# A change to a kernel

A Trainium2 kernel in raw Bass. Each change is traced through the code before it is run; then its result is given, and at the end why.

## The inputs

From the reference program:

~~~python
D_MODEL = 1024
BATCH = 1
SEQ = 512
DEPTH = 2
CHUNK = 64
N_MIXERS = 4
RMS_EPS = 1e-6
A_HEADS = 16
A_HEAD_DIM = D_MODEL // A_HEADS
A_WIDTH = A_HEADS * A_HEAD_DIM
A_LEFT_CHUNKS = 8
A_BAND = (A_LEFT_CHUNKS + 1) * CHUNK
A_MAX_REL = 256
A_REL_SIZE = (CHUNK - 1) + A_MAX_REL + 1
SG_FF = 6 * D_MODEL
SG_HALF = SG_FF // 2
SG_GROUPS = 8
SG_WINDOW = 128
GLA_HEADS = 4
GLA_KEY_WIDTH = D_MODEL // 2
GLA_VALUE_WIDTH = D_MODEL
GLA_DK = GLA_KEY_WIDTH // GLA_HEADS
GLA_DV = GLA_VALUE_WIDTH // GLA_HEADS
GLA_GATE_RANK = 16
GLA_TAU = 16.0
GLA_IN_WIDTH = 2 * GLA_KEY_WIDTH + 2 * GLA_VALUE_WIDTH + GLA_GATE_RANK
SB_HEADS = 16
SB_HEAD_DIM = D_MODEL // SB_HEADS
SB_WIDTH = SB_HEADS * SB_HEAD_DIM
SB_BLOCK = 128
FFN_HIDDEN = 4 * D_MODEL
DEPTH_2 = 1
ATTN_WIDTH = 512
N_HEADS = 8
HEAD_DIM = 64
N_KV_GROUPS = 2
HEADS_PER_GROUP = N_HEADS // N_KV_GROUPS
KV_WIDTH = N_KV_GROUPS * HEAD_DIM
CMP_LEN = 32
CMP_STRIDE = 16
CMP_HIDDEN = 256
SEL_BLOCK = 64
SEL_TOPN = 16
def setup_inputs(seed=0):
    out = dict(first_inputs(seed))
    for name, value in second_inputs(seed + 1).items():
        if name != "x":
            out[name + "_2"] = value
    return out
def setup_inputs(seed=0):
    import zlib
    import numpy as np
    out = dict(_drawn_inputs(seed))
    spreads = {}
    factors = {'norm_mix': 3.529,
     'a_q_gain': 8.0,
     'a_k_gain': 8.0,
     'a_rel_bias': 3.118,
     'b_v_gain': 6.637,
     'b_b_s': 5.618,
     'b_ada_2': 8.0,
     'norm_g_2': 8.0,
     'q_norm_g_2': 8.0,
     'k_cmp_norm_g_2': 21.679,
     'k_slc_norm_g_2': 8.0,
     'k_win_norm_g_2': 8.0,
     'cmp_pos_k_2': 8.0,
     'cmp_pos_v_2': 8.0,
     'cmp_w1_k_2': 6.278,
     'cmp_w2_k_2': 6.613,
     'ssm_a_re_2': 64.0,
     'ssm_a_im_2': 64.0,
     'ssm_log_dt_2': 64.0,
     'ssm_b_re_2': 64.0,
     'ssm_b_im_2': 64.0,
     'ssm_c_re_2': 64.0,
     'ssm_c_im_2': 64.0,
     'glu_w_2': 3.521,
     'glu_b_2': 200.0}
    for name, (base, spread) in spreads.items():
        noise = np.random.default_rng([zlib.crc32(name.encode()), seed]).standard_normal(out[name].shape)
        drawn = base * np.exp(spread * noise) if base else spread * noise
        out[name] = __import__('jax').numpy.asarray(drawn.astype(out[name].dtype))
    for name, factor in factors.items():
        out[name] = (out[name] * factor).astype(out[name].dtype)
    return out
~~~

## The kernel

This version passes the check below. Parts that the changes do not touch are left out, as marked.

~~~python
import concourse.bass as bass
from concourse import mybir
from concourse.alu_op_type import AluOpType as ALU
from contextlib import ExitStack
import math
F32 = mybir.dt.float32
F32R = mybir.dt.float32r
ACT = mybir.ActivationFunctionType
AX = mybir.AxisListType
P = 128
T = 512
D = 1024
KT = D // P
TT = T // P
SLAB = 2048
# ... lines 16 to 26 left out
S_FFN0 = S_AOUT + N_AOUT
S_BV = S_FFN0 + N_FFN
S_BUO = S_BV + N_BV
S_FFN1 = S_BUO + N_BUO
# ... lines 31 to 42 stand in the diff
ADA2_TILES = 24
N_ADA = 2 * ADA_TILES + ADA2_TILES
ADA_FIRST = 12
ADA_QKV = 16
A_HEADS, HD = 16, 64
SG_HALF, SG_GROUPS = 3072, 8
H_HEADS, H_GROUPS, N_BR = 8, 2, 3
CMP_N, CMP_PAD = 31, 32
G_ALL, CH, ST, L = 32, 16, 64, 8
NCH = T // L
GB = 8
# ... lines 54 to 56 left out
def program(nc, I, out):
    ctx = ExitStack()
    with ctx:
        sems = {}
        def sem(name):
            if name not in sems:
                sems[name] = ctx.enter_context(nc.semaphore(name))
            return sems[name]
        def sb(name, shape, dt=F32):
            return ctx.enter_context(nc.sbuf_tensor(name, shape, dt))
        ARENA = nc.sbuf_base + 31 & ~31
        placed = [0]
        def at(name, offset, shape, dt=F32):
# ... lines 70 to 72 left out
        def seq(name, shape, dt=F32):
# ... lines 74 to 79 left out
        h_hi = seq("h_hi", [P, KT, T], F32R)
        h_lo = seq("h_lo", [P, KT, T], F32R)
        w_raw = seq("w_raw", [P, 2, SLAB])
        w_hi = seq("w_hi", [P, SLAB], F32R), seq("w_hi1", [P, SLAB], F32R)
        w_lo = seq("w_lo", [P, SLAB], F32R), seq("w_lo1", [P, SLAB], F32R)
# ... lines 85 to 91 left out
        eps = seq("eps", [P, 1])
# ... lines 93 to 105 left out
        pre = at("pre", 18 * K, [P, KT, T])
# ... lines 107 to 112 left out
        a_v = at("a_v", 32 * K, [P, TT, D])
# ... lines 114 to 127 left out
        za = at("za", 0, [P, 4, T])
        zs = at("zs", 8 * K, [P, 4, T])
        uT = at("uT", 16 * K, [P, 4, T])
        hq = at("hq", 24 * K, [P, 4, T])
        hqr = at("hqr", 32 * K, [P, 4, T])
        hk = at("hk", 40 * K, [P, 2, T])
# ... lines 134 to 145 left out
        crT = at("crT", 72 * K, [P, 2, T])
        bl_hi = at("bl_hi", 76 * K, [P, 16, 2 * CMP_PAD], F32R)
        bl_lo = at("bl_lo", 80 * K, [P, 16, 2 * CMP_PAD], F32R)
        bl = at("bl", 84 * K, [P, 16, 2 * CMP_PAD])
# ... lines 150 to 164 left out
        posT = seq("posT", [P, 2, 32])
        w2c = seq("w2c", [P, 2, 2, HD])
        hdn = seq("hdn", [P, 2, 2, 2 * CMP_PAD])
# ... lines 168 to 170 left out
        kst = seq("kst", [CMP_PAD, 4])
# ... lines 172 to 181 left out
        U = at("U", 24 * K, [NCH, G_ALL, L * CH])
        UT = at("UT", 40 * K, [P, G_ALL, NCH])
# ... lines 184 to 213 left out
        ps = [ctx.enter_context(nc.psum_tensor(f"ps{b}", [P, 512], F32)) for b in range(8)]
        block = ctx.enter_context(nc.Block())
        class Count:
            def __init__(self):
                self.at, self.turn, self.reg = {}, {}, None
# ... lines 219 to 221 left out
            def add(self, name, n=1):
                self.at[name] = self.at.get(name, 0) + n
                return self(name)
            def base(self, name):
                return self.at.get(name, 0)
# ... lines 227 to 233 left out
                    self.at[name] = before.get(name, 0) + turns * turn.get(name, 0)
                self.reg, self.turn = None, {}
        def ps_of(c):
            return ps[c.base("bank") % 8]
# ... lines 238 to 247 stand in the diff
                sp.dma_start(tile[:], I[name]).then_inc(sem("consts_in"), 16)
            q = ADA_FIRST // 4
            for i in range(4):
                sp.dma_start(ada_first[:, q * i:q * (i + 1), :], I["ada"][q * i:q * (i + 1)].rearrange("k p d -> p k d"))\
                  .then_inc(sem(f"first_in{i}"), 16)
            for s in range(2):
                sp.dma_start(w_raw[:, s, :], I["slabs"][s]).then_inc(sem(f"raw_in{s}"), 16)
            with sp.Fori(1, N_SLABS // 2) as i:
                for s in range(2):
                    sp.wait_ge(sem("lo_done"), i * 2 + (s - 1))
                    sp.dma_start(w_raw[:, s, :], I["slabs"][i * 2 + s]).then_inc(sem(f"raw_in{s}"), 16)
# ... lines 259 to 263 left out
        def _(gp):
            for s in range(2):
                gp.dma_start(cond[:, s, :], I["c"][s:s + 1, :].to_broadcast([P, D])).then_inc(sem("c_in"), 16)
            gp.memset(ones[:], 1.0).then_inc(sem("ones_set"), 1)
            gp.memset(eps[:], EPS).then_inc(sem("ones_set"), 1)
            def ada(k0, k1):
                for k in range(k0, k1):
                    if k >= ADA_FIRST + 2:
# ... lines 272 to 278 stand in the diff
                        gp.wait_ge(sem("s_done"), TT * (h - 2))
                    gp.dma_start(a_bias[:, h % 3, :], I["a_bias"][h]).then_inc(sem(f"bias_in{h % 3}"), 16)
                if h >= 2:
                    ada(16 + ADA_QKV + h - 2, 16 + ADA_QKV + h - 1)
            with gp.Fori(0, ADA_TILES // 2) as i:
                for s in range(2):
                    gp.wait_ge(sem("ada_used"), i * 2 + (ADA_TILES + s - 1))
                    gp.dma_start(ada_raw[:, s, :], I["ada"][i * 2 + (ADA_TILES + s)]).then_inc(sem(f"ada_in{s}"), 16)
            gp.wait_ge(sem("slab_used"), S_BV)
            gp.dma_start(b_ws[:], I["b_ws"]).then_inc(sem("bws_in"), 16)
            gp.dma_start(b_bs[:], I["b_bs"][0:1].to_broadcast([P, SG_GROUPS, P])).then_inc(sem("bws_in"), 16)
            with gp.Fori(0, ADA2_TILES // 2) as i:
                for s in range(2):
                    gp.wait_ge(sem("ada_used"), i * 2 + (2 * ADA_TILES + s - 1))
                    gp.dma_start(ada_raw[:, s, :], I["ada"][i * 2 + (2 * ADA_TILES + s)]).then_inc(sem(f"ada_in{s}"), 16)
# ... lines 294 to 310 left out
        def _(pe):
# ... lines 312 to 318 left out
            def three(o, w, x, start, stop, weights_move=False):
                for n, (a, b) in enumerate(((0, 0), (0, 1), (1, 0))):
                    l, r = (x[a], w[b]) if weights_move else (w[a], x[b])
                    last = mm(o, l, r, start=start and n == 0, stop=stop and n == 2)
                return last
            def slab_t(x, nk=KT, tiles=2, ready=None, first=True, final=True, after=None, banks=None, n=T):
                s = c.base("slab") % 2
                wait(pe, "lo_done", c("slab", 1))
                for m in range(tiles):
                    b = banks[m] if banks else bank()
                    for k in range(nk):
                        if ready and m == 0:
                            pe.wait_ge(sem(ready[0]), c(ready[1], k + 1))
                        if x is H and c.reg is None:
                            h_ready(k)
                        cols = slice((k * tiles + m) * P, (k * tiles + m + 1) * P)
                        last = three(b[:, 0:n], (w_hi[s][:, cols], w_lo[s][:, cols]), (x[0](k), x[1](k)),
                                     first and k == 0, final and k == nk - 1)
                    last.then_inc(sem("slab_used" if m == tiles - 1 else "acc_full"), 1)
                    if after:
                        after(m)
                if ready:
                    c.add(ready[1], nk)
                c.add("slab")
# ... lines 343 to 358 left out
                            last.then_inc(sem("slab_used"), 1)
                        elif half:
                            last.then_inc(sem("acc_full"), 1)
                    c.add("slab")
            def sums(k):
# ... lines 364 to 367 left out
                for t in range(TT):
                    last = mm(norm_bank[0][:, t:t + 1], sq_x[:, k % 2, t * P:(t + 1) * P], ones[:, 0:1], start=k == 0 and t == 0,
# ... lines 370 to 372 left out
            def spread():
                pe.wait_ge(sem("ndiag"), TT * c("norm"))
                b = bank()
                for t in range(TT):
                    last = mm(b[:, t * P:(t + 1) * P], ones[:], diag[:, t, :], start=True, stop=True)
# ... lines 378 to 394 left out
            def transposes(src, signal, parts=P):
                b, col = bank(), 0
                for a in src:
                    w = a.shape[0]
                    last = nc.tensor.transpose(b[0:a.shape[-1], col:col + w], a, ident[0:w, 0:w])
                    col += w
                last.then_inc(sem(signal), 1)
            def attention(units, score, value, pre, extra=lambda s: None):
                U = len(units)
                for s in range(U + 4):
# ... lines 405 to 410 left out
                    if 0 <= u < U:
# ... lines 412 to 416 left out
                        for j in range(0, n, P):
                            w = min(P, n)
                            last = nc.tensor.transpose(b[0:w, j:j + P], pt[:, u % 4, j:j + w], ident[:])
                        last.then_inc(sem(pre + "t_full"), 1)
                    u = s - 4
                    if 0 <= u < U:
                        pe.wait_ge(sem(pre + "pt_ready"), u + 1)
                        if u >= 2:
                            pe.wait_ge(sem(pre + "o_done"), u - 1)
                        n = score(units[u])[2]
                        pt, nb = (a_pt if pre == "" else h_pt), max(1, n // P)
                        for j in range(nb):
                            w = min(P, n)
# ... lines 430 to 435 stand in the diff
                    slab_t(H)
                for s in range(4):
                    slab_t(hid, ready=("hid_lo_done", "hid") if s == 0 else None)
                for _ in c.loop(pe, QUARTERS - 2, turn):
                    for _ in range(4):
                        slab_t(H)
                    for s in range(4):
                        slab_t(hid, ready=("hid_lo_done", "hid") if s == 0 else None)
                for _ in range(4):
                    slab_t(H)
                down_and_sums(hid, ready=("hid_lo_done", "hid"))
# ... lines 447 to 457 left out
                        transposes([a_qn[:, p % 2, t, b * P:(b + 1) * P] for t in range(TT)], "xp_full")
            pe.wait_ge(sem("acc_free"), c("bank"))
            def score_a(u):
# ... lines 461 to 467 stand in the diff
            pe.wait_ge(sem("xo_lo"), KT)
            down_and_sums(H)
            ffn()
            for _ in range(6):
                panel_natural()
            pe.wait_ge(sem("bws_masked"), 1)
            for ch in range(CHUNKS):
                for s in range(4):
                    def mix(m):
# ... lines 477 to 480 left out
                        for t in range(TT):
                            last = mm(b[:, t * P:(t + 1) * P], b_v[:, t, gm * P:(gm + 1) * P], b_ws[:, gm // 3, :], start=True, stop=True)
                        last.then_inc(sem("mix_full"), 1)
# ... lines 484 to 493 left out
            b = bank()
            for t in range(TT):
                for k in range(KT):
# ... lines 497 to 504 stand in the diff
            for i in range(4):
                transposes([h_qr[:, t, i * P:(i + 1) * P] for t in range(TT)], "hx_full")
            pe.wait_ge(sem("hk_done"), 1)
            for i in range(2):
                transposes([h_kr[:, t, i * P:(i + 1) * P] for t in range(TT)], "hx_full")
            for kind in range(2):
                pe.wait_ge(sem("bl_done"), kind + 1)
                bs = [bank(), bank()]
# ... lines 513 to 518 stand in the diff
                for g in range(H_GROUPS):
                    for m in range(2):
                        col = (kind * 2 + g) * HD
# ... lines 522 to 527 stand in the diff
            def score_h(u):
                i, g, it, br = u
                r, ts = slice(HD * g, HD * g + HD), slice(it * P, (it + 1) * P)
                if br == 0:
                    return hq[r, i, ts], kcT[r, :], CMP_PAD
                return hqr[r, i, ts], hk[r, br - 1, 0:P * (it + 1)], P * (it + 1)
# ... lines 534 to 540 stand in the diff
            pe.wait_ge(sem("hx_done"), 4)
            for ct in range(4):
                for jj in range(2):
                    transposes([uT[:, ct, :].rearrange("p (n j) -> p j n", j=L)[:, 4 * jj + j, :] for j in range(4)], "u_full")
# ... lines 545 to 548 left out
            for blk in range(NBLK):
# ... lines 550 to 553 left out
                for q in range(2):
                    b = bank()
                    for g in range(4):
                        last = mm(b[0:CH, g * P:(g + 1) * P], bbo[:, 4 * q + g, :], Hc[:, 4 * q + g, 0:L * CH], start=True, stop=True)
                    last.then_inc(sem("kt_full"), 1)
                pe.wait_ge(sem("gt_done"), 2 * (blk + 1))
                for q in range(2):
                    b = bank()
                    for g in range(GB):
                        last = mm(b[:, g * NCH:(g + 1) * NCH], Gt[:, g, q * P:(q + 1) * P], UT[:, blk * GB + g, :], start=True, stop=True)
# ... lines 564 to 567 left out
                for g in range(GB):
# ... lines 569 to 571 left out
                    last = mm(o1, Hs[:, g, CH:], t_b[:, g, 0:NCH - 1], start=False, stop=True)
# ... lines 573 to 586 left out
        def _(act):
            c = Count()
            A = nc.scalar.activation
            def split():
                n = c.base("split")
                if c.reg is None and n >= N_SLABS:
                    return
                s = n % 2
                act.wait_ge(sem(f"raw_in{s}"), (c("split", -s) if c.reg is None else c("split", -s)) * 8 + 16)
                wait(act, "slab_used", c("split", -1))
                A(w_hi[s][:], w_raw[:, s, :], ACT.Copy).then_inc(sem("hi_done"), 1)
                c.add("split")
            def full(m, tiles=2):
                if m == tiles - 1:
                    act.wait_ge(sem("slab_used"), c("slab", 1))
                else:
                    act.wait_ge(sem("acc_full"), c.add("full"))
                b = ps_of(c)
                c.add("bank")
                return b
            def skip_t(tiles=2):
                split()
                c.add("full", tiles - 1)
                c.add("bank", tiles)
                c.add("slab")
            def natural(use):
                split()
                c.add("slab")
                split()
                for t in range(TT):
                    use(t, full(t, TT)) if use else (c.add("bank"), c.add("full", t < TT - 1))
                c.add("slab")
# ... lines 619 to 635 left out
            def norm(shift):
# ... lines 637 to 639 left out
                A(stat[:, 0:TT], b[:, 0:TT], ACT.Sqrt, bias=eps[:], scale=1.0 / D).then_inc(sem("nstd"), 1)
                c.add("bank", 2)
                for k in range(KT):
                    if k < KT - 1:
                        act.wait_ge(sem("npre"), (KT - 1) * (n - 1) + k + 1)
# ... lines 645 to 654 stand in the diff
                        w = min(P, n)
                        act.wait_ge(sem(pre + "t_full"), u + 1)
                        if u >= 3:
                            act.wait_ge(sem(pre + "o_full"), u - 2)
                        A(PT[0:w, u % 3, 0:max(P, n)], ps[3 + u % 2][0:w, 0:max(P, n)], ACT.Copy).then_inc(sem(pre + "pt_ready"), 1)
                    if s < U:
                        n = width(units[s])
                        act.wait_ge(sem(pre + "s_done"), s + 1)
                        if s >= 4:
                            act.wait_ge(sem(pre + "t_full"), s - 3)
                        if s >= 8:
                            act.wait_ge(sem(pre + "inv_done"), s - 7)
                        A(Pm[:, s % 4, 0:n], S[:, s % 3, 0:n], ACT.Exp, bias=neg_max[:, s % 8:s % 8 + 1], scale=-1.0,
                          accum_out=row_sum[:, s % 8:s % 8 + 1]).then_inc(sem(pre + "p_ready"), 1)
            def ffn():
                turn = dict(slab=8, split=8, bank=16, full=8)
                for part in range(3):
                    for _ in (c.loop(act, QUARTERS - 2, turn) if part == 1 else range(1)):
                        for s in range(4):
                            split()
                            for m in range(2):
                                g = 2 * s + m
                                b = full(m)
                                A(relu[:, g % 2, :], b[:], ACT.Relu).then_inc(sem("relu_done"), 1)
                                if g:
                                    high(g - 1, 1)
                            c.add("slab")
                        high(KT - 1, 0)
                        if part < 2:
                            for s in range(4):
                                skip_t()
                        else:
                            down_and_squares()
            def high(g, behind):
                act.wait_ge(sem("acc_free"), c("bank", -behind))
# ... lines 690 to 699 left out
            for kind, p in A_WALK:
                if kind == "p":
                    def square_a(t, b):
                        wait(act, "a_red", p)
                        A(a_sq[:, t, :], b[:], ACT.Square).then_inc(sem("a_sq_done"), 1)
                    natural(square_a)
                    act.wait_ge(sem("a_red"), p + 1)
                    A(rstd[:], stat[:], ACT.Sqrt, bias=eps[:], scale=1.0 / HD).then_inc(sem("a_std"), 1)
                elif kind == "v":
# ... lines 709 to 715 stand in the diff
                c.add("bank")
            down_and_squares()
            norm(24)
            ffn()
            norm(48)
            for p in range(6):
                natural(lambda t, b: A(b_v[:, t, p * 512:(p + 1) * 512], b[:], ACT.Gelu).then_inc(sem("bv_done"), 1))
            act.wait_ge(sem("v_red"), 1)
            A(stat[:, 0:TT], stat[:, 0:TT], ACT.Sqrt, bias=eps[:], scale=1.0 / SG_HALF).then_inc(sem("v_std"), 1)
# ... lines 725 to 732 left out
                        act.wait_ge(sem("acc_free"), c("bank"))
# ... lines 734 to 747 left out
            A(rstd[:], stat[:], ACT.Sqrt, bias=eps[:], scale=1.0 / HD).then_inc(sem("h_std"), 1)
# ... lines 749 to 751 left out
            natural(square_k)
            act.wait_ge(sem("h_red"), 2)
            A(rstd[:, 0:16], stat[:, 0:16], ACT.Sqrt, bias=eps[:], scale=1.0 / HD).then_inc(sem("h_std"), 1)
# ... lines 755 to 779 stand in the diff
                c.add("bank")
            A(par["dt"][:], par["dt"][:], ACT.Exp).then_inc(sem("dt_done"), 1)
            act.wait_ge(sem("ang_done"), 1)
            A(par["r1"][:], par["xr"][:], ACT.Exp).then_inc(sem("trig_done"), 1)
            A(par["r8"][:], par["xr"][:], ACT.Exp, scale=float(L)).then_inc(sem("trig_done"), 1)
            A(par["sn"][:], par["th"][:], ACT.Sin).then_inc(sem("trig_done"), 1)
            A(par["h2"][:], par["th"][:], ACT.Sin, scale=0.5).then_inc(sem("trig_done"), 1)
            act.wait_ge(sem("yn_done"), 8)
            A(ynat[:], ynat[:], ACT.Gelu_apprx_tanh).then_inc(sem("yn_gelu"), 1)
            c.add("bank", 8 + 4 + NBLK * 7 + 8)
            for ct in range(4):
                act.wait_ge(sem("yt_done"), ct + 1)
                A(y_hi[:, ct, :], yT[:, ct, :], ACT.Copy).then_inc(sem("y_hi_done"), 1)
# ... lines 793 to 797 left out
                    act.wait_ge(sem("acc_free"), c("bank", -2))
# ... lines 799 to 805 left out
        def _(dve):
            c = Count()
            V = nc.vector
            tt, ts_, stt, cp = V.tensor_tensor, V.tensor_scalar, V.scalar_tensor_tensor, V.tensor_copy
            def step(ins, *more):
                for i in (ins, *more):
                    i.then_inc(sem("dve_step"), 1)
                    c.add("step")
                dve.wait_ge(sem("dve_step"), c("step"))
            def split():
                n = c.base("split")
                if c.reg is None and n >= N_SLABS:
                    return
                s = n % 2
                dve.wait_ge(sem("hi_done"), c("split", 1))
                tt(w_lo[s][:], w_raw[:, s, :], w_hi[s][:].bitcast(F32), ALU.subtract).then_inc(sem("lo_done"), 1)
                c.add("split")
            def full(m, tiles=2):
                if m == tiles - 1:
                    dve.wait_ge(sem("slab_used"), c("slab", 1))
                else:
                    dve.wait_ge(sem("acc_full"), c.add("full"))
                b = ps_of(c)
                c.add("bank")
                return b
            def free(ins, n=1):
                ins.then_inc(sem("acc_free"), n)
            def freed():
                dve.wait_ge(sem("acc_free"), c("bank"))
            def ada(n, which):
                for _ in range(n):
                    o, s = c.base("ada") - ada_base[0], c.base("ada") % 2
                    first = c.reg is None and c.base("ada") < ADA_FIRST
                    if first:
                        dve.wait_ge(sem(f"first_in{c.base('ada') * 4 // ADA_FIRST}"), 16)
                    else:
                        dve.wait_ge(sem(f"ada_in{s}"), c("ada", -s - ADA_FIRST) * 8 + 16)
                    w = ada_first[:, c.base("ada"), :] if first else ada_raw[:, s, :]
                    V.tensor_tensor_reduce(out=w, in0=w, in1=cond[:, which, :], scale=1.0, scalar=0.0, op0=ALU.mult, op1=ALU.add,
                                           accum_out=mod_s[:, o:o + 1]).then_inc(sem("ada_used"), 1)
                    c.add("ada")
# ... lines 847 to 865 left out
            def natural(use):
                split()
                c.add("slab")
                split()
                for t in range(TT):
                    use(t, full(t, TT))
                c.add("slab")
            def norm(i, shift):
# ... lines 874 to 878 left out
                for t in range(TT):
                    ts_(diag[:, t, :], ident[:], rstd[:, t:t + 1], None, ALU.mult).then_inc(sem("ndiag"), 1)
# ... lines 881 to 883 left out
                for k in range(KT):
                    ins = stt(pre[:, k, :], xT[:, k, :], mod_a[:, k:k + 1], b[:], ALU.mult, ALU.mult)
                    if k < KT - 1:
                        ins.then_inc(sem("npre"), 1)
                    else:
                        free(ins)
                for k in range(KT):
# ... lines 891 to 897 stand in the diff
                    if s < U:
                        n = width(units[s])
                        dve.wait_ge(sem(pre + "s_full"), s + 1)
                        if s >= 3:
                            dve.wait_ge(sem(pre + "p_ready"), s - 2)
# ... lines 903 to 909 stand in the diff
                        V.reciprocal(row_inv[:, u % 8:u % 8 + 1], row_sum[:, u % 8:u % 8 + 1]).then_inc(sem(pre + "inv_done"), 1)
                        dve.wait_ge(sem(pre + "inv_done"), u + 1)
                        combine(u, units[u])
            def ffn(g, tiles, which):
                turn = dict(slab=8, split=8, bank=16, full=8, hid=KT, ada=tiles, mod=1)
                share = [(tiles * (s + 1)) // 8 - tiles * s // 8 for s in range(8)]
                for part in range(3):
                    ada_base[0] = c.base("ada")
                    for _ in (c.loop(dve, QUARTERS - 2, turn) if part == 1 else range(1)):
                        quarter(g, share, which, part == 2)
# ... lines 920 to 948 left out
            for kind, p in A_WALK:
                if kind == "p":
# ... lines 951 to 953 left out
                    V.tensor_reduce(stat[:], a_sq[:].rearrange("p t (h d) -> p (t h) d", d=HD), AX.X, ALU.add).then_inc(sem("a_red"), 1)
                    dve.wait_ge(sem("a_std"), p + 1)
                    step(V.reciprocal(stat[:], rstd[:]))
                    for t in range(TT):
                        free(tt(a_qn[:, p % 2, t, :].rearrange("p (h d) -> p h d", d=HD), banks[t][:].rearrange("p (h d) -> p h d", d=HD),
                                stat[:, 8 * t:8 * t + 8].unsqueeze(2).to_broadcast([P, 8, HD]), ALU.mult))
                    freed()
                    V.engine_nop().then_inc(sem("qn_done"), 1)
# ... lines 962 to 968 stand in the diff
                        o = (a_qT if p < 2 else a_kT)[:, 4 * (p % 2) + i, :]
                        free(ts_(o, ps_of(c)[:], aqk_g[:, p // 2:p // 2 + 1], HD ** -0.5 if p < 2 else 1.0, ALU.mult, ALU.mult))
                        c.add("bank")
            ada_put()
            def mask_a(u):
# ... lines 974 to 977 left out
            def combine_a(u, unit):
                h, it = unit
                dve.wait_ge(sem("o_full"), u + 1)
                ts_(a_o[:, it, h * HD:(h + 1) * HD], ps[5 + u % 2][:, 0:HD], row_inv[:, u % 8:u % 8 + 1], None, ALU.mult).then_inc(sem("o_done"), 1)
                if it == 1:
# ... lines 983 to 989 stand in the diff
                dve.wait_ge(sem("xo_lo"), i + 1)
                free(V.engine_nop())
                c.add("bank")
# ... lines 993 to 997 left out
            V.memset(b_ws[HD:P, :, 0:HD], 0.0).then_inc(sem("bws_masked"), 1)
# ... lines 999 to 1076 left out
            rope(h_kn, h_kr, 4, "hk_done")
            dve.wait_ge(sem("gates_full"), 1)
            b = ps_of(c)
            c.add("bank")
# ... lines 1081 to 1133 stand in the diff
            step(cp(kcn[:], b[0:CMP_PAD, 0:2 * HD].rearrange("n (g d) -> n g d", d=HD)),
                 cp(vc[:], b[0:CMP_PAD, 2 * HD:4 * HD].rearrange("n (g d) -> n g d", d=HD)))
            free(tt(kcsq[:], kcn[:], kcn[:], ALU.mult))
            freed()
            V.tensor_reduce(kst[:, 0:2], kcsq[:], AX.X, ALU.add).then_inc(sem("kc_red"), 1)
            dve.wait_ge(sem("kc_std"), 1)
# ... lines 1140 to 1145 stand in the diff
            dve.wait_ge(sem("gts_done"), 1)
            def mask_h(u):
                i, g, it, br = u
                return h_cmask[:, it, :] if br == 0 else h_mask[:, P * (TT - 1 - it):T]
            def combine_h(u, unit):
# ... lines 1151 to 1156 left out
                o, p_ = h_o[:, it, hp * HD:(hp + 1) * HD], ps[5 + u % 2][:, 0:HD]
                if br == 0:
                    ins = ts_(o, p_, w, None, ALU.mult)
                else:
# ... lines 1161 to 1167 stand in the diff
                dve.wait_ge(sem("hxo_full"), i + 1)
                tt(h_pt[:, i % 2, :], ps_of(c)[:], za[:, i, :], ALU.mult).then_inc(sem("hxo_gated"), 1)
                dve.wait_ge(sem("hxo_hi"), i + 1)
                tt(h_lo[:, i, :], h_pt[:, i % 2, :], h_hi[:, i, :].bitcast(F32), ALU.subtract).then_inc(sem("hx_done"), 1)
# ... lines 1172 to 1215 left out
            for q in range(8):
                dve.wait_ge(sem("u_full"), q + 1)
                ct, jj = q // 2, q % 2
                src = ps_of(c)[0:NCH, :].rearrange("n (j g c) -> n j g c", j=4, g=8)
                for j in range(4):
                    ins = cp(U[:, 8 * ct:8 * ct + 8, (4 * jj + j) * CH:(4 * jj + j + 1) * CH], src[:, j, :, :])
# ... lines 1222 to 1316 left out
            for q in range(8):
# ... lines 1318 to 1320 left out
                for g in range(4):
                    ins = cp(dst[:, 4 * q + g, :, :], src[:, g, :, :])
# ... lines 1323 to 1359 left out
def kernel(**inputs):
# ... lines 1361 to 1365 left out
    def natural(w):
        K, N = w.shape
        return w.reshape(K // 512, 4, 128, N // 512, 512).transpose(3, 0, 2, 1, 4).reshape(-1, 128, SLAB)
    def transposed(w):
        K, N = w.shape
        return w.reshape(8, 128, N // 256, 256).transpose(2, 1, 0, 3).reshape(-1, 128, SLAB)
    def down(w, parts):
        return [transposed(x) for x in np.split(w, parts, axis=0)]
    def ffn(l):
        up = np.split(transposed(a["ffn_w1"][l]), QUARTERS)
        return [x for pair in zip(up, down(a["ffn_w2"][l], QUARTERS)) for x in pair]
# ... lines 1377 to 1381 left out
    cols = np.cumsum([0, 512] + [128] * 6 + [512, 24, 512, 512])
    q, kcr, vcr, ksl, vsl, kwn, vwn, z_a, g_br, u, z_s = (w[:, cols[i]:cols[i + 1]] for i in range(11))
    heads = lambda m, n: m.reshape(m.shape[0], 8, n)[:, order].reshape(m.shape[0], 8 * n)
# ... lines 1385 to 1395 stand in the diff
    A = {"slabs": slabs, "ada": np.concatenate([ada(a["ada_w"][0]), ada(a["ada_w"][1]), ada(a["w_ada_2"][0])]),
         "xT": a["x"][0].T.reshape(KT, 128, T).transpose(1, 0, 2), "ident": np.eye(128),
         "norm_g": np.stack([col(a["norm_mix"][0]), col(a["norm_ffn"][0]), col(a["norm_mix"][1]), col(a["norm_ffn"][1]),
                             col(a["norm_g_2"][0])], 1),
         "mod_b": np.concatenate([col(a["ada_b"][0]), col(a["ada_b"][1]), col(a["b_ada_2"][0])], 1),
         "aqk_g": np.stack([np.tile(a["a_q_gain"][0], 2), np.tile(a["a_k_gain"][0], 2)], 1),
         "bv_g": col(a["b_v_gain"][0]), "c": np.concatenate([a["c"], a["c_2"]])}
    p, y = np.arange(128)[:, None], np.arange(T)[None, :]
    bias = a["a_rel_bias"][0][:, np.clip(p - y + 384, -63, 256) + 63]
# ... lines 1405 to 1409 left out
    tiles = lambda m: m.reshape(TT, 128, -1).transpose(1, 0, 2)
# ... lines 1411 to 1419 left out
    ks, kw = a["k_slc_norm_g_2"][0], a["k_win_norm_g_2"][0]
# ... lines 1421 to 1423 left out
    A["posT"] = np.tile(np.stack([a["cmp_pos_k_2"][0].T, a["cmp_pos_v_2"][0].T], 1), (2, 1, 1))
    A["w2c"] = np.stack([a[f"cmp_w2_{x}_2"][0].reshape(2, 128, 64).transpose(1, 0, 2) for x in "kv"], 1)
    A["glu_b"] = col(a["glu_b_2"][0])
    half = np.repeat([-1.0, 1.0], 64)
# ... lines 1428 to 1439 left out
    arrays, I = {}, {}
# ... lines 1441 to 1443 left out
        I[name] = nc.dram_tensor(f"in_{name}", v.shape, F32, kind="ExternalInput").ap()
# ... lines 1445 to 1449 left out
~~~

## The check

Each version is built for the chip and then run in the instruction-level simulator with its race detector on. The run must end, and the outputs must be finite and agree with the reference within bounds. A version can fail by a data race, a semaphore race, a deadlock, NaN or inf, wrong values, a read of memory that it has not written, or a refusal by the build. The simulator fills memory that was never written with NaN and refuses most reads of bytes that still belong to an earlier tile.

## Change 1, to the kernel above

~~~diff
--- before.py
+++ after.py
@@ -31,12 +31,10 @@
 S_HQ = S_FFN1 + N_FFN
 S_HKV = S_HQ + 2
 S_HCR = S_HKV + 2
-S_HZA = S_HCR + 1
-S_HZS = S_HZA + 2
-S_HU = S_HZS + 2
-S_HCK = S_HU + 2
-S_HCV = S_HCK + 2
-S_HGLU = S_HCV + 2
+S_HCK = S_HCR + 2
+S_HCV = S_HCK + 3
+S_HU = S_HCV + 4
+S_HGLU = S_HU + 2
 S_HOUT = S_HGLU + 1
 N_SLABS = S_HOUT + 4
 ADA_TILES = 48
@@ -238,10 +236,22 @@
         def wait(eng, name, value):
             if not isinstance(value, int) or value > 0:
                 eng.wait_ge(sem(name), value)
-        A_WALK = [("p", 0), ("p", 1), ("x", 0), ("p", 2), ("x", 1), ("p", 3), ("x", 2), ("v", 0), ("x", 3), ("v", 1)]
+        A_WALK = [("p", 0), ("p", 1), ("x", 0), ("p", 2), ("x", 1), ("p", 3), ("x", 2), ("v", 0), ("x", 3)]
         UNITS_A = [(h, it) for h in range(A_HEADS) for it in range(TT)]
         UNITS_H = [(i, g, it, br) for i in range(4) for g in range(H_GROUPS) for it in range(TT) for br in range(N_BR)]
         NUA, NUH = len(UNITS_A), len(UNITS_H)
+        class Side:
+            def __init__(self, per, uses):
+                self.per, self.uses, self.steps = per, uses, -(-KT // per) + 1
+            def tiles(self, s):
+                u, r = divmod(s, self.steps)
+                return (u, range(r * self.per, min(KT, (r + 1) * self.per))) if u < 2 * self.uses else (0, ())
+            def copy(self, s):
+                u, r = divmod(s, self.steps)
+                return u if r == self.steps - 1 and u < 2 * self.uses else None
+            def slab(self, s):
+                return s % (self.uses * self.steps) == 0 and s < 2 * self.uses * self.steps
+        SIDE_A, SIDE_H = Side(3, TT), Side(2, 2)
         @block.sync
         def _(sp):
             for name, tile in (("xT", xT), ("ident", ident), ("norm_g", norm_g), ("mod_b", mod_b), ("aqk_g", aqk_g), ("bv_g", bv_g)):
@@ -272,7 +282,7 @@
                         gp.wait_ge(sem("ada_used"), k - 1)
                     gp.dma_start(ada_raw[:, k % 2, :], I["ada"][k]).then_inc(sem(f"ada_in{k % 2}"), 16)
             ada(ADA_FIRST, 16 + ADA_QKV)
-            gp.wait_ge(sem("acc_free"), 40)
+            gp.wait_ge(sem("acc_free"), 2 + 4 * len(A_WALK))
             for h in range(A_HEADS + 2):
                 if h < A_HEADS:
                     if h >= 3:
@@ -430,6 +440,21 @@
                             last = mm(ps[5 + u % 2][:, 0:HD], pt[0:w, u % 3, j * P:(j + 1) * P], value(units[u], j), start=j == 0, stop=j == nb - 1)
                         last.then_inc(sem(pre + "o_full"), 1)
                     extra(s)
+            def side(plan, s, pair, base=[0]):
+                u, ks = plan.tiles(s)
+                sl = c.base("slab") % 2
+                if plan.slab(s):
+                    wait(pe, "lo_done", c("slab", 1))
+                for k in ks:
+                    if k == 0:
+                        wait(pe, "side_free", base[0])
+                        base[0] += 1
+                    o, w, x, move = pair(u, k, sl)
+                    last = three(o, w, x, k == 0, k == KT - 1, weights_move=move)
+                    if k == KT - 1:
+                        last.then_inc(sem("slab_used" if u % plan.uses == plan.uses - 1 else "acc_full"), 1)
+                        if u % plan.uses == plan.uses - 1:
+                            c.add("slab")
             def ffn(norm_next=True):
                 turn, hid = dict(slab=8, bank=16, hid=KT), tile_of(hid_hi, hid_lo)
                 for _ in range(4):
@@ -461,7 +486,15 @@
                 h, it = u
                 r = slice(HD * (h % 2), HD * (h % 2) + HD)
                 return a_qT[r, h // 2, it * P:(it + 1) * P], a_kT[r, h // 2, 0:P * (it + 1)], P * (it + 1)
-            attention(UNITS_A, score_a, lambda u, j: a_v[:, j, u[0] * HD:(u[0] + 1) * HD], "")
+            def value_a(u, j):
+                if u == (8, 0):
+                    pe.wait_ge(sem("side_free"), 2 * TT)
+                return a_v[:, j, u[0] * HD:(u[0] + 1) * HD]
+            def pair_a(u, k, sl):
+                t, cols = u % TT, slice(k * 256, (k + 1) * 256)
+                return (ps[7][:, 0:256], (w_hi[sl][:, cols], w_lo[sl][:, cols]),
+                        (h_hi[:, k, t * P:(t + 1) * P], h_lo[:, k, t * P:(t + 1) * P]), True)
+            attention(UNITS_A, score_a, value_a, "", lambda s: side(SIDE_A, s, pair_a))
             pe.wait_ge(sem("o_done"), NUA)
             for i in range(KT):
                 transposes([a_o[:, t, i * P:(i + 1) * P] for t in range(TT)], "xo_full")
@@ -497,8 +530,8 @@
                     last = three(b[:, t * 24:(t + 1) * 24], (wg_hi[:, k, :], wg_lo[:, k, :]),
                                  (h_hi[:, k, t * P:(t + 1) * P], h_lo[:, k, t * P:(t + 1) * P]), k == 0, k == KT - 1, weights_move=True)
             last.then_inc(sem("gates_full"), 1)
-            for _ in range(7):
-                slab_t(H)
+            slab_t(H)
+            slab_t(H)
             pe.wait_ge(sem("hq_done"), 1)
             for i in range(4):
                 transposes([h_qn[:, t, i * P:(i + 1) * P] for t in range(TT)], "hx_full")
@@ -513,6 +546,7 @@
                 for s in range(2):
                     x = (lambda k, s=s: bl_hi[:, 8 * s + k, :]), (lambda k, s=s: bl_lo[:, 8 * s + k, :])
                     slab_t(x, banks=bs, first=s == 0, final=s == 1, n=2 * CMP_PAD)
+                slab_t(H)
             pe.wait_ge(sem("hdn_done"), 2)
             b = bank()
             for kind in range(2):
@@ -522,6 +556,7 @@
                         last = mm(b[0:CMP_PAD, col:col + HD], hdn[:, kind, m, g * CMP_PAD:(g + 1) * CMP_PAD], w2c[:, kind, m, :],
                                   start=m == 0, stop=m == 1)
             last.then_inc(sem("kc_full"), 1)
+            slab_t(H)
             pe.wait_ge(sem("kcn_done"), 1)
             transposes([kcn[:].rearrange("n g d -> n (g d)")], "kct_full")
             pe.wait_ge(sem("acc_free"), c("bank"))
@@ -534,7 +569,10 @@
             def value_h(u, j):
                 i, g, it, br = u
                 return vc[:, g, :] if br == 0 else hv[:, j, (br - 1) * P + g * HD:(br - 1) * P + (g + 1) * HD]
-            attention(UNITS_H, score_h, value_h, "h")
+            def pair_h(u, k, sl):
+                cols = slice((2 * k + u % 2) * P, (2 * k + u % 2 + 1) * P)
+                return ps[7][:], (w_hi[sl][:, cols], w_lo[sl][:, cols]), (h_hi[:, k, :], h_lo[:, k, :]), False
+            attention(UNITS_H, score_h, value_h, "h", lambda s: side(SIDE_H, s, pair_h))
             pe.wait_ge(sem("ho_done"), NUH)
             for i in range(4):
                 transposes([h_o[:, t, i * P:(i + 1) * P] for t in range(TT)], "hxo_full")
@@ -645,10 +683,23 @@
                     else:
                         act.wait_ge(sem("acc_free"), c("bank"))
                     A(h_hi[:, k, :], pre[:, k, :], ACT.Identity, bias=mod[:, shift + k:shift + k + 1]).then_inc(sem("nhi"), 1)
-            def attention(units, width, pre):
+            def side(plan, s, place, base=[0]):
+                if plan.slab(s):
+                    split()
+                u = plan.copy(s)
+                if u is not None:
+                    if u % plan.uses == plan.uses - 1:
+                        c.add("slab")
+                        act.wait_ge(sem("slab_used"), c("slab"))
+                    else:
+                        act.wait_ge(sem("acc_full"), c.add("full"))
+                    o = place(u)
+                    A(o, ps[7][:, 0:o.shape[-1]], ACT.Copy).then_inc(sem("side_free"), 1)
+            def attention(units, width, pre, plan, place):
                 U = len(units)
                 S, Pm, PT = (a_s, a_p, a_pt) if pre == "" else (h_s, h_p, h_pt)
                 for s in range(U + 3):
+                    side(plan, s, place)
                     u = s - 3
                     if 0 <= u < U:
                         n = width(units[u])
@@ -709,7 +760,8 @@
                     natural(None)
                 else:
                     c.add("bank", 4)
-            attention(UNITS_A, lambda u: P * (u[1] + 1), "")
+            attention(UNITS_A, lambda u: P * (u[1] + 1), "", SIDE_A,
+                      lambda u: a_v[:, u % TT, 512 + 256 * (u // TT):768 + 256 * (u // TT)])
             for i in range(KT):
                 act.wait_ge(sem("xo_full"), i + 1)
                 A(h_hi[:, i, :], ps_of(c)[:], ACT.Copy).then_inc(sem("xo_hi"), 1)
@@ -755,25 +807,27 @@
             c.add("bank")
             act.wait_ge(sem("gates_copied"), 1)
             A(h_gts[:], h_gts[:], ACT.Sigmoid).then_inc(sem("gts_done"), 1)
-            for _ in range(7):
+            skip_t()
+            skip_t()
+            c.add("bank", 10)
+            for kind in range(2):
+                for _ in range(2):
+                    split()
+                    c.add("slab")
+                c.add("full", 1)
+                c.add("bank", 2)
+                act.wait_ge(sem("hdn_copied"), kind + 1)
+                A(hdn[:, kind, :, :], hdn[:, kind, :, :], ACT.Gelu_apprx_tanh).then_inc(sem("hdn_done"), 1)
                 skip_t()
+            act.wait_ge(sem("kc_red"), 1)
+            A(kst[:, 0:2], kst[:, 0:2], ACT.Sqrt, bias=eps[0:CMP_PAD, :], scale=1.0 / HD).then_inc(sem("kc_std"), 1)
+            skip_t()
+            c.add("bank", 2)
             act.wait_ge(sem("z_copied"), 1)
             A(za[:], za[:], ACT.Silu).then_inc(sem("z_done"), 1)
             A(zs[:], zs[:], ACT.Silu).then_inc(sem("z_done"), 1)
-            c.add("bank", 10)
-            for kind in range(2):
-                split()
-                c.add("slab")
-                split()
-                c.add("slab")
-                c.add("full", 2)
-                c.add("bank", 2)
-                act.wait_ge(sem("hdn_copied"), kind + 1)
-                A(hdn[:, kind, :, :], hdn[:, kind, :, :], ACT.Gelu_apprx_tanh).then_inc(sem("hdn_done"), 1)
-            act.wait_ge(sem("kc_red"), 1)
-            A(kst[:, 0:2], kst[:, 0:2], ACT.Sqrt, bias=eps[0:CMP_PAD, :], scale=1.0 / HD).then_inc(sem("kc_std"), 1)
-            c.add("bank", 2)
-            attention(UNITS_H, lambda u: CMP_PAD if u[3] == 0 else P * (u[2] + 1), "h")
+            attention(UNITS_H, lambda u: CMP_PAD if u[3] == 0 else P * (u[2] + 1), "h", SIDE_H,
+                      lambda u: uT[:, u, :])
             for i in range(4):
                 act.wait_ge(sem("hxo_gated"), i + 1)
                 A(h_hi[:, i, :], h_pt[:, i % 2, :], ACT.Copy).then_inc(sem("hxo_hi"), 1)
@@ -891,7 +945,7 @@
                     dve.wait_ge(sem("nhi"), KT * (n - 1) + k + 1)
                     stt(h_lo[:, k, :], pre[:, k, :], mod[:, shift + k:shift + k + 1], h_hi[:, k, :].bitcast(F32), ALU.add, ALU.subtract)\
                         .then_inc(sem("nlo"), 1)
-            def attention(units, width, mask, combine, pre, extra=lambda s: None):
+            def attention(units, width, mask, combine, pre, plan):
                 U = len(units)
                 S = a_s if pre == "" else h_s
                 for s in range(U + 4):
@@ -903,7 +957,8 @@
                         V.tensor_tensor_reduce(out=S[:, s % 3, 0:n], in0=ps[s % 3][:, 0:n], in1=mask(units[s]), scale=-1.0,
                                                scalar=3e38, op0=ALU.add, op1=ALU.min, accum_out=neg_max[:, s % 8:s % 8 + 1])\
                          .then_inc(sem(pre + "s_done"), 1)
-                    extra(s)
+                    if plan.slab(s):
+                        split()
                     u = s - 4
                     if 0 <= u < U:
                         dve.wait_ge(sem(pre + "p_ready"), u + 1)
@@ -962,7 +1017,7 @@
                     ada(3, 0)
                 elif kind == "v":
                     natural(lambda t, b: free(cp(a_v[:, t, p * 512:(p + 1) * 512], b[:])))
-                    ada(2, 0)
+                    ada(4, 0)
                 else:
                     for i in range(4):
                         dve.wait_ge(sem("xp_full"), 4 * p + i + 1)
@@ -983,7 +1038,9 @@
                     ada(1, 0)
                 if it == TT - 1 and h % 8 == 7:
                     ada_put()
-            attention(UNITS_A, lambda u: P * (u[1] + 1), mask_a, combine_a, "")
+            attention(UNITS_A, lambda u: P * (u[1] + 1), mask_a, combine_a, "", SIDE_A)
+            c.add("slab", 2)
+            c.add("full", 2 * (TT - 1))
             for i in range(KT):
                 dve.wait_ge(sem("xo_hi"), i + 1)
                 tt(h_lo[:, i, :], ps_of(c)[:], h_hi[:, i, :].bitcast(F32), ALU.subtract).then_inc(sem("xo_lo"), 1)
@@ -1081,53 +1138,59 @@
             step(cp(h_gts[:], b[:, 0:TT * 24].rearrange("p (t n) -> p t n", n=24)))
             V.engine_nop().then_inc(sem("gates_copied"), 1)
             free(V.engine_nop())
-            for tile, tiles in ((crT, 2), (za, 4), (zs, 4), (uT, 4)):
-                for s in range(tiles // 2):
-                    split()
-                    for m in range(2):
-                        b = full(m)
-                        free(cp(tile[:, 2 * s + m, :], b[:]))
-                    c.add("slab")
-                if tile is zs:
-                    freed()
-                    V.engine_nop().then_inc(sem("z_copied"), 1)
-            freed()
-            for i in range(8):
-                dve.wait_ge(sem("hx_full"), i + 1)
-                free(ts_((hq if i < 4 else hqr)[:, i % 4, :], ps_of(c)[:], HD ** -0.5, None, ALU.mult))
-                c.add("bank")
-            for i in range(2):
-                dve.wait_ge(sem("hx_full"), 9 + i)
-                free(cp(hk[:, i, :], ps_of(c)[:]))
-                c.add("bank")
-            step(V.memset(bl[:], 0.0))
-            for kind in range(2):
+            def half(tile, k):
+                split()
+                for m in range(2):
+                    b = full(m)
+                    free(cp(tile[:, 2 * k + m, :], b[:]))
+                c.add("slab")
+            def blocks(kind):
                 ins = []
                 src = crT[:, kind, :].rearrange("p (n l) -> p l n", l=16)
                 for lp in range(2):
                     for g in range(H_GROUPS):
                         r = slice(HD * g, HD * g + HD)
-                        for half in range(2):
-                            ins.append(tt(bl[HD * lp:HD * lp + HD, 8 * half:8 * half + 8, CMP_PAD * g:CMP_PAD * g + CMP_N],
-                                          src[r, :, half:half + CMP_N].rearrange("p (a b) n -> p a b n", b=2)[:, :, lp, :],
-                                          posT[r, kind, 16 * half:16 * half + 16].rearrange("p (a b) -> p a b", b=2)[:, :, lp].unsqueeze(2)
+                        for half_ in range(2):
+                            ins.append(tt(bl[HD * lp:HD * lp + HD, 8 * half_:8 * half_ + 8, CMP_PAD * g:CMP_PAD * g + CMP_N],
+                                          src[r, :, half_:half_ + CMP_N].rearrange("p (a b) n -> p a b n", b=2)[:, :, lp, :],
+                                          posT[r, kind, 16 * half_:16 * half_ + 16].rearrange("p (a b) -> p a b", b=2)[:, :, lp].unsqueeze(2)
                                           .to_broadcast([HD, 8, CMP_N]), ALU.add))
                 step(*ins)
-                if kind:
-                    dve.wait_ge(sem("slab_used"), S_HCK + 2)
+            def split_blocks(kind):
                 step(cp(bl_hi[:], bl[:]))
                 tt(bl_lo[:], bl[:], bl_hi[:].bitcast(F32), ALU.subtract).then_inc(sem("bl_done"), 1)
                 dve.wait_ge(sem("bl_done"), kind + 1)
+            half(crT, 0)
+            freed()
+            step(V.memset(bl[:], 0.0))
+            blocks(0)
+            split_blocks(0)
+            half(za, 0)
+            for i in range(8):
+                dve.wait_ge(sem("hx_full"), i + 1)
+                free(ts_((hq if i < 4 else hqr)[:, i % 4, :], ps_of(c)[:], HD ** -0.5, None, ALU.mult))
+                c.add("bank")
+            for i in range(2):
+                dve.wait_ge(sem("hx_full"), 9 + i)
+                free(cp(hk[:, i, :], ps_of(c)[:]))
+                c.add("bank")
+            for kind in range(2):
                 split()
                 c.add("slab")
+                if kind == 0:
+                    blocks(1)
                 split()
-                c.add("full", 1)
                 for m in range(2):
                     b = full(m)
                     free(cp(hdn[:, kind, m, :], b[:, 0:2 * CMP_PAD]))
                 freed()
                 V.engine_nop().then_inc(sem("hdn_copied"), 1)
                 c.add("slab")
+                if kind == 0:
+                    split_blocks(1)
+                    half(za, 1)
+                else:
+                    half(zs, 0)
             dve.wait_ge(sem("kc_full"), 1)
             b = ps_of(c)
             c.add("bank")
@@ -1140,6 +1203,9 @@
             step(V.reciprocal(kst[:, 2:4], kst[:, 0:2]))
             step(tt(kcn[:], kcn[:], kst[:, 2:4].unsqueeze(2).to_broadcast([CMP_PAD, 2, HD]), ALU.mult))
             tt(kcn[:], kcn[:], kcg_b[:].unsqueeze(1).to_broadcast([CMP_PAD, 2, HD]), ALU.mult).then_inc(sem("kcn_done"), 1)
+            half(zs, 1)
+            freed()
+            V.engine_nop().then_inc(sem("z_copied"), 1)
             dve.wait_ge(sem("kct_full"), 1)
             free(cp(kcT[:], ps_of(c)[:, 0:CMP_PAD]))
             c.add("bank")
@@ -1161,7 +1227,9 @@
                     dve.wait_ge(sem("ho_done"), u)
                     ins = stt(o, p_, w, o, ALU.mult, ALU.add)
                 ins.then_inc(sem("ho_done"), 1)
-            attention(UNITS_H, lambda u: CMP_PAD if u[3] == 0 else P * (u[2] + 1), mask_h, combine_h, "h")
+            attention(UNITS_H, lambda u: CMP_PAD if u[3] == 0 else P * (u[2] + 1), mask_h, combine_h, "h", SIDE_H)
+            c.add("slab", 2)
+            c.add("full", 2)
             dve.wait_ge(sem("z_done"), 2)
             dve.wait_ge(sem("ho_done"), NUH)
             for i in range(4):
@@ -1385,11 +1453,13 @@
     w_out = a["w_out_2"][0]
     w_out = np.concatenate([w_out[:512].reshape(8, 64, D)[order].reshape(512, D), w_out[512:]])
     glu = a["glu_w_2"][0].reshape(4, 128, 512).transpose(1, 0, 2).reshape(1, 128, SLAB)
-    slabs = np.concatenate([natural(a["a_w_in"][0]), transposed(a["a_w_out"][0])] + ffn(0)
+    a_in = a["a_w_in"][0]
+    za = transposed(heads(z_a, 64))
+    slabs = np.concatenate([natural(a_in[:, :2560]), transposed(a_in[:, 2560:]), transposed(a["a_w_out"][0])] + ffn(0)
                            + [natural(b_in[:, SG_HALF:])] + b_slabs + ffn(1)
                            + [natural(heads(q, 64)), natural(np.concatenate([ksl, kwn, vsl, vwn], 1)),
-                              transposed(np.concatenate([kcr, vcr], 1)), transposed(heads(z_a, 64)), transposed(z_s), transposed(u)]
-                           + down(a["cmp_w1_k_2"][0], 2) + down(a["cmp_w1_v_2"][0], 2) + [glu, transposed(w_out)])
+                              transposed(np.concatenate([kcr, vcr], 1)), za[:1]] + down(a["cmp_w1_k_2"][0], 2) + [za[1:]]
+                           + down(a["cmp_w1_v_2"][0], 2) + [transposed(z_s), transposed(u), glu, transposed(w_out)])
     assert slabs.shape == (N_SLABS, 128, SLAB), slabs.shape
     col = lambda v: v.reshape(-1, 128).T
     ada = lambda m: m.T.reshape(-1, 128, D)
~~~

### Trace

1. The diff, in order.
- Slab constants: `S_HZA` and `S_HZS` go; `S_HCK`, `S_HCV` and `S_HU` move.
- `A_WALK` loses `("v", 1)`; class `Side` yields per-step matmul chunks, copies and splits.
- GpSimd: the `acc_free` threshold 40 becomes `2 + 4 * len(A_WALK)`.
- PE: `side` matmuls into `ps[7]` inside both attentions, with semaphores `side_free`, `acc_full`, `slab_used`; `value_a` waits; the seven `slab_t(H)` calls become five, spread out.
- ACT: its own `side` copies `ps[7]` into `a_v` or `uT`; the order and counts of the compression section change.
- DVE: `half`, `blocks`, `split_blocks`; `ada(4, 0)`; new order for `za`, `zs`, `bl`, `hdn`; extra counts after each attention.
- Host: the slab concatenation is reordered.

2. Do the slab positions agree? From `S_HCR`: cr 1, za[:1] 1, so `S_HCK = S_HCR + 2`. Then cmp_k 2 and za[1:] 1 give +3; cmp_v 2 and zs 2 give +4; u 2 gives `S_HGLU`. The total is 11, as before. The attention input has 5 natural panels (10 slabs) plus 2 transposed slabs, 12 as before. PE consumes crT, za0, cmp_k, za1, cmp_v, zs0, zs1, u, which is the host order. Closed. Whether an unseen line still names `S_HZA` cannot be read here.

3. GpSimd threshold and ada. `A_WALK` has 9 entries, so the wait is 2 + 36 = 38. ACT counts 2 banks in `norm` and 4 per walk entry; PE's own `acc_free` wait at `c("bank")` before attention needs that same total. The old 40 stopped two frees short of 42; the new value takes every free, including the last x3 ones. ada tiles in the walk: 4 * 3 + 4 = 16 = `ADA_QKV`, so GpSimd's last `ada_used` wait, k - 1 = 30, is reachable. Closed.

4. Side work in the first attention. `Side(3, TT)`: steps = 3 + 1 = 4, with 8 uses over s = 0..31. Use 0 runs k 0-2, 3-5, 6-7 at s = 0, 1, 2 and ACT copies at s = 3; use 3 ends at s = 14 with `slab_used`; use 7 ends at s = 30 and is copied at s = 31. Use u waits `side_free` for u before k = 0, so `ps[7]` is not overwritten before its copy. Scores use banks 0-2, transposes 3-4, outputs 5-6, so bank 7 is separate.
Unit (8, 0) is index 32, read by PE at s = 36 after `pe.wait_ge(sem("side_free"), 2 * TT)` = 8. Earlier heads read columns below 512 while ACT writes 512 and up. Slab columns `k * 256` fit `transposed`, whose last axes are (8, 256). Six `acc_full` and two `slab_used` match `c.add("full", 2 * (TT - 1))` and `c.add("slab", 2)`. Closed.

5. Can the first attention's split lock up? DVE splits at s = 0 and s = 16 and waits for `hi_done`, which ACT raises at the start of the same step. At s = 16 ACT needs at most the slab that PE finished in `extra(14)`. PE's `extra(14)` comes before anything of step 16 and needs no later ACT step. No cycle appears.

6. Bank rotation in the last section. PE takes crT 2, za0 2, transposes 10, cmp_k 2, za1 2, cmp_v 2, zs0 2, kc 1, zs1 2, kct 1: 26. DVE takes them in the same order, and ACT adds 4 + 10 + 4 + 4 + 2 + 2 = 26. Banks agree.

7. Does the `acc_full` count agree there too? Each two-tile `slab_t` runs `last.then_inc(sem("slab_used" if m == tiles - 1 else "acc_full"), 1)` for every slab, whatever `first` or `final` say. One kind calls it twice with `banks=bs`, so `acc_full` rises by 2 per kind. The old DVE code put `c.add("full", 1)` before its two `full(m)` calls, making 2; the old ACT code added 2.
The new DVE loop has `split()`, `c.add("slab")`, `split()`, then `for m in range(2): b = full(m)`. The line `c.add("full", 1)` is removed, so DVE counts 1. ACT also adds only 1. The diff does not touch `slab_t`. The counts disagree with the increments.

8. Run kind 0 with F increments of `acc_full` before it and slabs j and j + 1. PE slab j, m = 0, makes F + 1; slab j + 1, m = 0, makes F + 2 and is the one that completes `bs[0]`. DVE's `full(0)` now waits for F + 1, which slab j alone meets. It then runs `free(cp(hdn[:, kind, 0, :], b[:, 0:2 * CMP_PAD]))` on `bs[0]`, while PE's 24 matmuls of slab j + 1 into `bs[0]` need no signal from that copy.

9. Could something else order that copy after slab j + 1's first tile? The second `split()` waits on `hi_done`, and ACT's split of slab n waits `slab_used` for n - 1. With two weight buffers a split runs at most one slab ahead, so n is at most j + 2 and the wait proves only that slab j is used. `blocks(1)` and its `step` wait on DVE's own semaphore. `full(1)` does wait for `slab_used` of j + 1, but comes after the copy of m = 0. Nothing orders the copy against the accumulation: a PE write and a VectorE read of one PSUM bank and the same bytes. The Trainium skill's PSUM page says such an overlap is a collision that the hardware does not arbitrate.

10. The shift persists. In `half(za, 1)` DVE's `full(0)` asks for F + 2, already supplied by slab j + 1, so it may read its bank before the za matmuls. After kind 1 the lag is 2, and `half(zs, 0)` and `half(zs, 1)` have the same fault. ACT's lag makes its u = 0 wait in the second attention's `side` pass early, so it can copy `ps[7]` before use 0 finishes. All these waits are too low, never too high, so the slip alone causes no deadlock.

11. Remaining places. The removed wait at `S_HCK + 2` guarded `bl_hi`; `split_blocks(1)` now follows `full(1)` on slab j + 1, which proves PE has read the old blocks. `bl` itself is read only by DVE, and `dve.wait_ge(sem("bl_done"), 1)` precedes `blocks(1)`. `h_hi` is rewritten only after `hxo_gated`, behind PE transposes issued after the side matmuls. `uT` is written by ACT ahead of `hxo_hi` on its FIFO queue, which leads to `hx_done` 4 before PE reads it. These close.

12. Weighing. The layouts, the first attention and the bank rotation hold. The missing `acc_full` count is certain, and its first effect is the unordered read of `bs[0]` in kind 0, which a race detector can report on any schedule. Stale values would follow only where the timing also goes wrong. The forecast is a data race between PE's matmul writes and DVE's `hdn` copy.

Verdict before the run: it fails with a data race (chance of passing: 4 in 100).

### Result

The version failed with a data race.

~~~text
PsumBankConflict: PSUM bank conflict (core 0): DVE READ(ps5) and the earlier PE WRITE(ps5) both use PSUM bank 5, partitions 0-31, and nothing orders them: the earlier instruction is PE instruction #6912 and engine DVE is only synchronized with PE instructions through #6892.
Prior Instruction I-7645 :  PE Matmult out=[dt.float32@ps5_set:[[512, 128], [1, 64]]] in=[dt.float32r@bl_lo_120_set+896:[[1024, 128], [1, 64]], dt.float32r@w_hi1_54_set+1536:[[2048, 128], [1, 128]]] start_tensor_calc=False stop_tensor_calc=False tile_size=(128, 128) tile_position=(0, 0) 
Current Instruction I-14382 : DVE TensorCopy wait:S[acc_full]>=140 out=[dt.float32@hdn_138_set:[[256, 128], [1, 64]]] in=[dt.float32@ps5_set:[[512, 128], [1, 64]]]  update:S[acc_free]++1
~~~

## Trying a fix

Steps 7 and 8 found this fault. `S[acc_full]>=140` is DVE's too-low wait. PE's matmul reads `bl_lo` at 896, block 14, and `w_hi1` at 1536, k = 6, m = 0: the second slab still adding into `ps5` during the `hdn` copy. ACT carries the same missing count.

~~~diff
--- before.py
+++ after.py
@@ -815,5 +815,5 @@
                     split()
                     c.add("slab")
-                c.add("full", 1)
+                c.add("full", 2)
                 c.add("bank", 2)
                 act.wait_ge(sem("hdn_copied"), kind + 1)
@@ -1181,4 +1181,5 @@
                     blocks(1)
                 split()
+                c.add("full", 1)
                 for m in range(2):
                     b = full(m)
~~~

DVE's `full(0)` now waits for the second slab's `acc_full`, and both readers count two per kind as PE does, so the `za`, `zs` and `side` waits line up again. PE supplies that count without needing the `hdn` copy, so no deadlock follows. The remaining risk is a fault hidden behind this one, most likely an arena overlap in left-out lines, since `bl` and `bl_hi` are now written before the `h_qn` and `h_qr` transposes. Chance of passing: 82 in 100.

The patched version passed the check.

The patched version passed the simulator's check and was not run on a chip. The patch cures the fault: DVE's copy now waits for the increment that completes the bank, and nothing of the change is given up. The run tried both hunks together, so ACT's count is not proven alone; it rests on PE's two increments per kind. The forecast's arena overlap was a guess at left-out lines, and the check found none.

## Why change 1 failed

The deciding rule is in the code: a wait by count proves that an increment has come only if its value also counts every increment ordered before that one, those that the consumer skips included. Before the change, DVE's `c.add("full", 1)` ahead of its two `full(m)` calls and ACT's `c.add("full", 2)` kept both counters level with PE. By the Trainium skill's PSUM page, a chip would be harmed when the two overlap: a TensorE write and a VectorE read of one bank and quadrant collide, and the reader mostly gets wrong data.

The trace in hindsight. The forecast was right, and steps 7 to 9 decided it. The message's #6892 fits step 9's finding that only the first slab is proved used. Step 10 named later effects of the same slip, in `half(za, 1)`, both `zs` halves and ACT's `ps[7]` copy; the failing run stopped before them, and in the patched version both counts are restored. Its pass also bears out, in the simulator, the closed checks on slab order, bank rotation, `bl`, `h_hi` and `uT`. Step 2 left unseen uses of `S_HZA` open; the patched version built and ran, so no such use stopped it.

To carry over. When a loop that consumes a counted semaphore is rewritten or reordered, recount the producer's increments per trip against each consumer's counter, including increments that a consumer skips without waiting, as in two slabs accumulating into one pair of banks.
